# A change to a kernel

A Trainium2 kernel in Tile. Each change is traced through the code before it is run; then its result is given, and at the end why.

## The inputs

From the reference program:

~~~python
D_MODEL = 1024
BATCH = 1
SEQ = 256
DEPTH = 4
N_MIXERS = 3
D_FF = 2816
LN_EPS = 1e-5
DEEPNORM_ALPHA = (2 * DEPTH) ** 0.25
DEEPNORM_BETA = (8 * DEPTH) ** -0.25
MACARON_WEIGHT = 0.5
SSM_EXPAND = 2
SSM_D_INNER = SSM_EXPAND * D_MODEL
SSM_HEAD_DIM = 64
SSM_HEADS = SSM_D_INNER // SSM_HEAD_DIM
SSM_GROUPS = 4
SSM_HEADS_PER_GROUP = SSM_HEADS // SSM_GROUPS
SSM_D_STATE = 128
SSM_CONV = 4
SSM_CHUNK = 256
SSM_CONV_DIM = SSM_D_INNER + 2 * SSM_GROUPS * SSM_D_STATE
SSM_IN_DIM = 2 * SSM_D_INNER + 2 * SSM_GROUPS * SSM_D_STATE + SSM_HEADS
ATT_HEAD_DIM = 64
FOX_HEADS = D_MODEL // ATT_HEAD_DIM
FOX_Q_BLOCK = 128
MOBA_HEADS = D_MODEL // ATT_HEAD_DIM
MOBA_BLOCK = 256
MOBA_TOPK = 3
MOBA_Q_BLOCK = 32
N_SSM_LAYERS = (DEPTH + 2) // 3
N_FOX_LAYERS = (DEPTH + 1) // 3
N_MOBA_LAYERS = DEPTH // 3
kernel_name = 'hybrid_ssd_fox_moba_macaron_deepnorm'
~~~

The reference program's inputs, by name, type and shape:

~~~text
x: float32 [1, 256, 1024]
ffn_w_gate: float32 [4, 2, 1024, 2816]
ffn_w_up: float32 [4, 2, 1024, 2816]
ffn_w_down: float32 [4, 2, 2816, 1024]
ln_g: float32 [4, 3, 1024]
ln_b: float32 [4, 3, 1024]
ssm_w_in: float32 [2, 1024, 5152]
ssm_conv_w: float32 [2, 4, 3072]
ssm_conv_b: float32 [2, 3072]
ssm_dt_bias: float32 [2, 32]
ssm_a_log: float32 [2, 32]
ssm_d: float32 [2, 32]
ssm_norm_w: float32 [2, 2048]
ssm_w_out: float32 [2, 2048, 1024]
fox_w_in: float32 [1, 1024, 3088]
fox_b_f: float32 [1, 16]
fox_w_out: float32 [1, 1024, 1024]
moba_w_in: float32 [1, 1024, 3072]
moba_w_out: float32 [1, 1024, 1024]
~~~

## The kernel

This version passes the check below.

~~~python
from contextlib import ExitStack, nullcontext
import numpy as np
import concourse.bass as bass
from concourse import mybir
from concourse.masks import make_identity, make_lower_triangular, make_upper_triangular
F32 = mybir.dt.float32
FR = mybir.dt.float32r
BF = mybir.dt.bfloat16
AF = mybir.ActivationFunctionType
ALU = mybir.AluOpType
AX = mybir.AxisListType
PSUM = bass.MemoryType.PSUM
D = 1024
S = 256
DEPTH = 4
DFF = 2816
KT = D // 128
NC_F = DFF // 256
ALPHA = (2 * DEPTH) ** 0.25
EPS = 1e-5
NEG = -1e30
D_INNER = 2048
N_GRP = 4
HPG = 8
N_HEAD = 32
ATT_H = 16
ATT_G = 4
LAG = 2
PF = 2
WB = 5
RB = 3
SSM_ORDER = ["X0", "Z0", "X1", "Z1", "O0", "X2", "Z2", "X3", "O1", "Z3",
             "O2", "O3"]
ATT_ORDER = ["V0", "Q0", "V1", "Q1", "V2", "Q2", "V3", "Q3", "O0", "O1", "O2", "O3"]
def mixer_of(layer):
    return ("ssm", "fox", "moba")[layer % 3], layer // 3
def build(tc, x, wst, ln_g, ln_b, sm_dt, sm_rows, sm_conv, sm_nw, fx_f, fx_b, out, plan=None):
    nc = tc.nc
    ctx = ExitStack()
    cpool = ctx.enter_context(tc.tile_pool(name="const", bufs=1))
    wpool = ctx.enter_context(tc.tile_pool(name="w", bufs=WB))
    rpool = ctx.enter_context(tc.tile_pool(name="raw", bufs=RB))
    spool = ctx.enter_context(tc.tile_pool(name="s", bufs=2))
    ps_a = ctx.enter_context(tc.tile_pool(name="psa", bufs=2, space=PSUM))
    ps_g = ctx.enter_context(tc.tile_pool(name="psg", bufs=2, space=PSUM))
    ps_t = ctx.enter_context(tc.tile_pool(name="pst", bufs=2, space=PSUM))
    dpool = ctx.enter_context(tc.tile_pool(name="dram", bufs=2, space=bass.MemoryType.DRAM))
    if plan is None:
        plan = []
        for l in range(DEPTH):
            plan += [("ffn", l, 3 * l), ("mix", l, 3 * l + 1), ("ffn", l, 3 * l + 2)]
    def T():
        return ps_t.tile([128, 512], F32, name="tp")
    def G():
        return ps_g.tile([128, 512], F32, name="gu")
    def GA(n):
        return ps_a.tile([128, 512], F32, name="ga", tag=f"acc{n}")
    def tmp(cols, tag, bufs, dt=F32):
        return spool.tile([128, cols], dt, name=tag, tag=tag, bufs=bufs)
    ident = cpool.tile([128, 128], F32, name="ident")
    make_identity(nc, ident)
    mhalf = cpool.tile([128, 1], F32, name="mhalf")
    nc.vector.memset(mhalf, -0.5)
    K = {}
    def consts():
        if K:
            return
        up = tmp(128, "t1", 5)
        make_upper_triangular(nc, up, val=1.0, diag=True)
        lo = tmp(128, "t1", 5)
        make_lower_triangular(nc, lo, val=1.0, diag=False)
        K["tri"] = cpool.tile([128, 128], FR, name="tri")
        nc.vector.tensor_copy(K["tri"], up)
        K["ntri"] = cpool.tile([128, 128], FR, name="ntri")
        nc.vector.tensor_scalar_mul(K["ntri"], up, -1.0)
        K["sel"] = cpool.tile([128, 32], FR, name="sel")
        nc.vector.tensor_add(K["sel"], ident[:, 0:32], ident[:, 32:64])
        K["strict"] = cpool.tile([128, 128], FR, name="strict")
        nc.vector.tensor_copy(K["strict"], lo)
        K["idb"] = cpool.tile([128, 128], BF, name="idb")
        nc.vector.tensor_copy(K["idb"], ident)
        K["mlo"] = cpool.tile([128, 128], BF, name="mlo")
        nc.vector.tensor_scalar_mul(K["mlo"], lo, NEG)
        K["mup"] = cpool.tile([128, 128], BF, name="mup")
        nc.vector.tensor_sub(up, up, ident)
        nc.vector.tensor_scalar_mul(K["mup"], up, NEG)
    def rep4(n):
        return K["idb"].unsqueeze(1).to_broadcast([128, n, 128])
    gbs = {}
    def ln_weights(i):
        if i not in gbs:
            gb = spool.tile([128, 2, D], F32, name="gb", bufs=1)
            for k, v in enumerate((ln_g, ln_b)):
                tc.keep_in_program_order(nc.sync.dma_start(gb[:, k], v[i:i + 1, :].to_broadcast([128, D])))
            gbs[i] = gb
        return gbs[i]
    def split(raw, wh, wl):
        a = nc.scalar.activation(wh, raw, AF.Copy)
        return a, nc.vector.tensor_sub(wl, raw, wh.bitcast(F32))
    def fetch(i):
        raw = rpool.tile([128, 2048], F32, name="raw")
        n = 1 if i == 0 else 4
        rv = raw.rearrange("p (a c) -> p a c", a=4)
        for k in range(0, 4, n):
            nc.sync.dma_start(rv[:, k:k + n], wst[i][k:k + n].rearrange("a p c -> p a c"))
        return raw
    def load(i, raw=None, pin=False):
        if raw is None:
            raw = fetch(i)
        wh = wpool.tile([128, 2048], FR, name="wh")
        wl = wpool.tile([128, 2048], FR, name="wl")
        for c in range(0, 2048, 512):
            sl = slice(c, c + 512)
            ins = split(raw[:, sl], wh[:, sl], wl[:, sl])
            if pin:
                for k in ins:
                    tc.keep_in_program_order(k)
        return wh, wl
    def mm3(o, xh, xl, wh, wl, start, stop):
        nc.tensor.matmul(o, xh, wh, start=start, stop=False)
        nc.tensor.matmul(o, xh, wl, start=False, stop=False)
        nc.tensor.matmul(o, xl, wh, start=False, stop=stop)
    class St:
        pass
    def transposes(src, n):
        tp = T()
        for j in range(n):
            nc.tensor.transpose(tp[:, j * 128:(j + 1) * 128], src[:, j * 128:(j + 1) * 128], ident)
        return tp
    def to_T(st, h):
        xh = spool.tile([128, KT, 128], FR, name=f"xh{st.t}", bufs=1)
        xl = spool.tile([128, KT, 128], FR, name=f"xl{st.t}", bufs=1)
        for half in range(2):
            tp = transposes(h[:, half * 512:half * 512 + 512], 4)
            sl = slice(half * 4, half * 4 + 4)
            split(tp.rearrange("p (a b) -> p a b", a=4), xh[:, sl], xl[:, sl])
        st.xh, st.xl = xh, xl
    def init(st):
        st.h = spool.tile([128, D], F32, name=f"h{st.t}", bufs=1)
        for c in range(0, D, 512):
            nc.sync.dma_start(st.h[:, c:c + 512], x[st.t * 128:(st.t + 1) * 128, c:c + 512])
    def layer_norm(st, c, i, last):
        acc = st.acc
        with tc.high_priority():
            gb = ln_weights(i)
            r = spool.tile([128, D], F32, name="r", tag="t4", bufs=2)
            stats = spool.tile([128, 2, 6], F32, name="stats")
            for n in range(2):
                sl = slice(n * 512, n * 512 + 512)
                nc.vector.scalar_tensor_tensor(r[:, sl], acc[n], c, st.h[:, sl], op0=ALU.mult, op1=ALU.add)
                nc.vector.bn_stats(stats[:, n], r[:, sl])
            mv = spool.tile([128, 2], F32, name="mv")
            nc.vector.bn_aggr(mv, stats.rearrange("p a b -> p (a b)"))
            ve = spool.tile([128, 1], F32, name="ve")
            nc.vector.tensor_scalar_add(ve, mv[:, 1:2], EPS / ALPHA ** 2)
            rstd = spool.tile([128, 1], F32, name="rstd")
            nc.gpsimd.tensor_tensor(rstd, ve, mhalf, op=ALU.pow)
            h = spool.tile([128, D], F32, name=f"h{st.t}", bufs=1)
            for n in range(2):
                sl = slice(n * 512, n * 512 + 512)
                nc.vector.scalar_tensor_tensor(r[:, sl], r[:, sl], mv[:, 0:1], gb[:, 0, sl],
                                               op0=ALU.subtract, op1=ALU.mult)
            for n in range(2):
                sl = slice(n * 512, n * 512 + 512)
                nc.vector.scalar_tensor_tensor(h[:, sl], r[:, sl], rstd, gb[:, 1, sl], op0=ALU.mult, op1=ALU.add)
                if last:
                    nc.sync.dma_start(out[st.t * 128:(st.t + 1) * 128, sl], h[:, sl])
            st.h = h
    def down(st, ah, al, w, first, last):
        wh, wl = w
        if first:
            st.acc = [ps_a.tile([128, 512], F32, name=f"acc{n}") for n in range(2)]
        for m in range(4):
            kk, n = (m % 2, m // 2) if last else (m // 2, m % 2)
            o = kk * 1024 + n * 512
            mm3(st.acc[n], ah[:, kk], al[:, kk], wh[:, o:o + 512], wl[:, o:o + 512],
                first and kk == 0, last and kk == 1)
    def proj512(st, ps, half, w):
        wh, wl = w
        for kk in range(4):
            k = half * 4 + kk
            mm3(ps, st.xh[:, k], st.xl[:, k], wh[:, kk * 512:(kk + 1) * 512], wl[:, kk * 512:(kk + 1) * 512],
                k == 0, k == KT - 1)
    def proj256(st, ps, w):
        wh, wl = w
        for k in range(KT):
            mm3(ps[:, :256], st.xh[:, k], st.xl[:, k], wh[:, k * 256:(k + 1) * 256], wl[:, k * 256:(k + 1) * 256],
                k == 0, k == KT - 1)
    def act_split(src, n):
        tp = transposes(src, n)
        pairs = []
        for m in range(0, n, 2):
            ah = spool.tile([128, 2, 128], FR, name="ah", bufs=5)
            al = spool.tile([128, 2, 128], FR, name="al", bufs=5)
            split(tp[:, m * 128:(m + 2) * 128].rearrange("p (a b) -> p a b", a=2), ah, al)
            pairs.append((ah, al))
        return pairs
    def turn_begin(a, n):
        b = spool.tile([128, 4, n, 32], F32, name="tb", bufs=2)
        nc.vector.transpose(b.rearrange("p q k t -> p (q k t)"), a.rearrange("p (k q j) -> p q k j", k=n, q=4))
        dr = dpool.tile([128, 128 * n], F32, name="turn", bufs=4)
        nc.gpsimd.dma_start(dr, b.rearrange("p q k t -> p (q k t)"))
        aT = spool.tile([128, 4, n, 32], F32, name="aT", bufs=5)
        dv = dr.rearrange("(i f) (q c) -> q f i c", i=4, q=4)
        for q in range(4):
            nc.gpsimd.dma_start(aT[32 * q:32 * q + 32].rearrange("p i k t -> p i (k t)"), dv[q])
        return aT
    def turn_end(aT):
        ah = spool.tile([128, 2, 128], FR, name="ah", bufs=5)
        al = spool.tile([128, 2, 128], FR, name="al", bufs=5)
        v4 = lambda v: v.rearrange("p k (i t) -> p k i t", i=4)
        ins = split(aT.rearrange("p i k t -> p k i t"), v4(ah), v4(al))
        tc.keep_in_program_order(ins[0])
        return ah, al
    def ffn(st, hook):
        acts, turns = {}, {}
        for c in range(NC_F):
            gu = G()
            for half in range(2):
                w = yield
                if half and c > 1:
                    acts[c - 2] = turn_end(turns.pop(c - 2))
                proj512(st, gu, half, w)
            tail = c == NC_F - 1
            with tc.high_priority() if tail else nullcontext():
                sg = tmp(256, "t1", 5)
                nc.scalar.activation(sg, gu[:, :256], AF.Silu)
                a = tmp(256, "t1", 5)
                nc.vector.tensor_mul(a, sg, gu[:, 256:])
                if not tail:
                    turns[c] = turn_begin(a, 2)
            if c == 4 and hook is not None:
                hook()
            for d in range(c - 2, NC_F if tail else c - 1):
                if d >= 0:
                    w = yield
                    if d == NC_F - 3:
                        acts[d + 1] = turn_end(turns.pop(d + 1))
                    down(st, *acts.pop(d), w, d == 0, d == NC_F - 1)
                    if d == NC_F - 3:
                        with tc.high_priority():
                            acts[NC_F - 1] = act_split(a, 2)[0]
    def small():
        return tmp(32, "sm", 16)
    def small_split(v):
        n = v.shape[1]
        h, l = tmp(128, "dah", 2, FR), tmp(128, "dal", 2, FR)
        r = 128 // n
        split(v.unsqueeze(1).to_broadcast([128, r, n]), h.rearrange("p (r n) -> p r n", r=r),
              l.rearrange("p (r n) -> p r n", r=r))
        return h, l
    def log1p_exp(v, n):
        ab = small()
        nc.scalar.activation(ab[:, :n], v, AF.Abs)
        e = small()
        nc.scalar.activation(e[:, :n], ab[:, :n], AF.Exp, scale=-1.0)
        den = small()
        nc.vector.tensor_scalar_add(den[:, :n], e[:, :n], 2.0)
        rec = small()
        nc.vector.reciprocal(rec[:, :n], den[:, :n])
        z = small()
        nc.vector.tensor_mul(z[:, :n], e[:, :n], rec[:, :n])
        z2 = small()
        nc.vector.tensor_mul(z2[:, :n], z[:, :n], z[:, :n])
        p = small()
        nc.vector.tensor_scalar_mul(p[:, :n], z2[:, :n], 1.0 / 17)
        for m in (15, 13, 11, 9, 7, 5, 3):
            nc.vector.scalar_tensor_tensor(p[:, :n], p[:, :n], 1.0 / m, z2[:, :n], op0=ALU.add, op1=ALU.mult)
        q = small()
        nc.vector.scalar_tensor_tensor(q[:, :n], p[:, :n], 1.0, z[:, :n], op0=ALU.add, op1=ALU.mult)
        return q
    def small_proj(st, w, n, bias):
        ps = G()
        for k in range(KT):
            nc.tensor.matmul(ps[:, :2 * n], st.xh[:, k], w[:, k], start=k == 0, stop=False, skip_group_check=True)
            nc.tensor.matmul(ps[:, :n], st.xl[:, k], w[:, k, 0:n], start=False, stop=k == KT - 1,
                             skip_group_check=True)
        v = small()
        nc.vector.tensor_add(v[:, :n], ps[:, :n], bias)
        nc.vector.tensor_add(v[:, :n], v[:, :n], ps[:, n:2 * n])
        return v[:, :n]
    def rows_T(h, l, mat, tag):
        ps = T()
        nc.tensor.matmul(ps[:, :128], h, mat, start=True, stop=False)
        nc.tensor.matmul(ps[:, :128], l, mat, start=False, stop=True)
        c = tmp(128, tag, 1, FR)
        nc.scalar.activation(c, ps[:, :128], AF.Copy)
        nc.vector.tensor_sub(c[32:64], ps[32:64, :128], c[32:64].bitcast(F32))
        return c
    def sel(j):
        return bc(K["sel"][:, j:j + 1], 128)
    def small_w(src, n):
        raw = tmp(KT * n, "t1", 5)
        nc.sync.dma_start(raw, src)
        w = spool.tile([128, KT, 2 * n], FR, name="dtw", bufs=1)
        rv = raw.rearrange("p (k n) -> p k n", k=KT)
        split(rv, w[:, :, 0:n], w[:, :, n:2 * n])
        return w
    def bc(ap, n):
        return ap.to_broadcast([128, n])
    ssms = {}
    def ssm_small(j):
        if j in ssms:
            return ssms[j]
        consts()
        s = St()
        s.dt = small_w(sm_dt[j], 32)
        s.rows = tmp(96, "rows", 1)
        nc.sync.dma_start(s.rows, bc(sm_rows[j:j + 1, :], 96))
        s.conv = spool.tile([128, 24, 5], F32, name="conv", bufs=1)
        nc.sync.dma_start(s.conv, sm_conv[j])
        s.na = tmp(32, "na", 1)
        nc.scalar.activation(s.na, s.rows[:, 32:64], AF.Exp)
        nc.vector.tensor_scalar_mul(s.na, s.na, -1.0)
        s.nw = {}
        s.xb, s.cv, s.B, s.xe = {}, {}, {}, {}
        ssms[j] = s
        return s
    def norm_row(s, j, g):
        if g not in s.nw:
            s.nw[g] = tmp(512, "nw", 2)
            tc.keep_in_program_order(nc.sync.dma_start(s.nw[g], bc(sm_nw[j:j + 1, g * 512:(g + 1) * 512], 512)))
        return s.nw[g]
    def ssm(st, j):
        t = st.t
        s = ssm_small(j)
        d = St()
        def stage_dt():
            v = small_proj(st, s.dt, 32, s.rows[:, :32])
            q = log1p_exp(v, 32)
            m = small()
            nc.vector.tensor_scalar_max(m, v, 0.0)
            d.dt = tmp(32, "dt", 2)
            nc.vector.scalar_tensor_tensor(d.dt, q, 2.0, m, op0=ALU.mult, op1=ALU.add)
            da = small()
            nc.vector.tensor_mul(da, d.dt, s.na)
            d.h, d.l = small_split(da)
        def stage_cum():
            ps = T()
            nc.tensor.matmul(ps[:, :128], d.h, K["tri"], start=True, stop=False)
            nc.tensor.matmul(ps[:, :128], d.l, K["tri"], start=False, stop=True)
            cr = tmp(128, "cumr", 2)
            nc.scalar.activation(cr[:32], ps[:32, :128], AF.Copy)
            d.cum = dpool.tile([32, 128], F32, name="cums")
            nc.sync.dma_start(d.cum, cr[:32])
            ps = T()
            for n, mat in enumerate(("tri", "strict")[:2 - t]):
                nc.tensor.matmul(ps[:, n * 32:n * 32 + 32], K[mat], d.h[:, :32], start=True, stop=False)
                nc.tensor.matmul(ps[:, n * 32:n * 32 + 32], K[mat], d.l[:, :32], start=False, stop=True)
            d.ncum = tmp(32, "ncum", 2)
            nc.vector.tensor_scalar_mul(d.ncum, ps[:, :32], -1.0)
            if t == 0:
                d.de = tmp(32, "de", 1)
                nc.scalar.activation(d.de, ps[:, 32:64], AF.Exp)
                nc.vector.tensor_mul(d.de, d.de, d.dt)
            else:
                d.ec = tmp(32, "ec", 1)
                nc.scalar.activation(d.ec, ps[:, :32], AF.Exp)
        mts, xds, ahs = {}, {}, {}
        def conv(g, lo, hi):
            xb, cv = s.xb[g], s.cv[g]
            for i in range(lo, hi):
                w = s.conv[:, g * 6 + i]
                nc.scalar.activation(cv[:, i], xb[:, i, 0:S], AF.Identity, scale=w[:, 0:1], bias=w[:, 4:5])
            for i in range(lo, hi):
                w = s.conv[:, g * 6 + i]
                for k in range(1, 4):
                    nc.vector.scalar_tensor_tensor(cv[:, i], xb[:, i, k:k + S], w[:, k:k + 1], cv[:, i],
                                                   op0=ALU.mult, op1=ALU.add)
            for i in range(lo, hi, 2):
                nc.scalar.activation(cv[:, i:i + 2], cv[:, i:i + 2], AF.Silu)
        bank, cbs, zss, y1s = {}, {}, {}, {}
        mine = slice(t * 128, t * 128 + 128)
        def stage_x(g):
            if t == 0:
                s.xb[g] = spool.tile([128, 6, S + 3], F32, name="xb", tag="t4", bufs=2)
                s.cv[g] = spool.tile([128, 6, S], F32, name="cv", tag="t4", bufs=2)
                nc.gpsimd.memset(s.xb[g][:, :, 0:3], 0.0)
            xc = tmp(512, "t2", 4)
            nc.scalar.activation(xc, bank.pop(g), AF.Copy)
            tp = transposes(xc, 4)
            nc.vector.tensor_copy(s.xb[g][:, 0:4, 3 + t * 128:131 + t * 128], tp.rearrange("p (a b) -> p a b", a=4))
            if t == 1:
                conv(g, 0, 4)
        def stage_bc(g):
            bcs = tmp(256, "t1", 5)
            nc.vector.tensor_copy(bcs, bank.pop(g)[:, :256])
            tp = transposes(bcs, 2)
            nc.vector.tensor_copy(s.xb[g][:, 4:6, 3 + t * 128:131 + t * 128], tp[:, :256].rearrange("p (a b) -> p a b", a=2))
            if t == 1:
                conv(g, 4, 6)
        def stage_back(g):
            cv = s.cv[g]
            h8 = slice(g * 8, g * 8 + 8)
            tp = T()
            for k in range(4):
                nc.tensor.transpose(tp[:, k * 128:(k + 1) * 128], cv[:, k, mine], ident)
            tp8 = tp.rearrange("p (a b) -> p a b", a=8)
            def times(tag, rows, bufs):
                o = tmp(512, tag, bufs)
                nc.vector.tensor_mul(o.rearrange("p (a b) -> p a b", a=8), tp8,
                                     rows[:, h8].unsqueeze(2).to_broadcast([128, 8, 64]))
                return o
            xds[g] = (times(f"xdt{t}", d.dt, 1 + t), times("xD", s.rows[:, 64:96], 2))
            if t == 0:
                s.xe[g] = times("xe", d.de, 1)
            tp = T()
            for n in range(1 + t):
                B = cv[:, 4, mine if n == 0 else slice(0, 128)]
                nc.tensor.matmul(tp[:, n * 128:(n + 1) * 128], B, cv[:, 5, mine], start=True, stop=True)
            cb = tmp(256, "t1", 5)
            nn = (1 + t) * 128
            nc.vector.tensor_mul(cb[:, :128], tp[:, :128], K["tri"].bitcast(F32))
            if t:
                nc.scalar.activation(cb[:, 128:], tp[:, 128:256], AF.Copy)
            cbs[g] = cb
            mts[g] = []
        def stage_off(g):
            yo = G()
            nc.tensor.matmul(yo, cbs[g][:, 128:256], s.xe[g], start=True, stop=True)
            w = tmp(512, "t2", 4)
            nc.vector.tensor_mul(w.rearrange("p (a b) -> p a b", a=8), yo.rearrange("p (a b) -> p a b", a=8),
                                 d.ec[:, g * 8:g * 8 + 8].unsqueeze(2).to_broadcast([128, 8, 64]))
            xD = xds[g][1]
            nc.vector.tensor_add(xD, xD, w)
        def stage_m(g, qd):
            e = spool.tile([128, 4, 128], F32, name="mt", bufs=5)
            h0 = g * 8 + qd * 4
            row = d.cum[h0:h0 + 4, :].rearrange("h l -> (h l)").unsqueeze(0)
            nc.sync.dma_start(e.rearrange("p a b -> p (a b)"), row.to_broadcast([128, 512]))
            for h in range(4):
                nc.vector.tensor_scalar(e[:, h], e[:, h], d.ncum[:, h0 + h:h0 + h + 1], 0.0, op0=ALU.add, op1=ALU.min)
            nc.scalar.activation(e, e, AF.Exp)
            nc.vector.tensor_mul(e, e, cbs[g][:, 0:128].unsqueeze(1).to_broadcast([128, 4, 128]))
            mts[g].append(e)
        def stage_y(g):
            mt, (xd, xD) = mts.pop(g), xds.pop(g)
            y = G()
            for h in range(8):
                c64 = slice(h * 64, h * 64 + 64)
                nc.tensor.matmul(y[:, c64], mt[h // 4][:, h % 4], xd[:, c64], start=True, stop=True)
            y1s[g] = tmp(512, "t2", 4)
            nc.vector.tensor_add(y1s[g], y, xD)
        def stage_z(g):
            z = bank.pop(g)
            th = zss[g] = tmp(512, "t2", 4)
            nc.scalar.activation(th, z, AF.Silu)
        def stage_n(g):
            nw = norm_row(s, j, g)
            th, y1 = zss.pop(g), y1s[g]
            nc.vector.tensor_mul(y1, y1, th)
            ss = small()
            nc.scalar.activation(th, y1, AF.Square, accum_out=ss[:, 0:1])
            nc.vector.tensor_scalar(ss[:, 1:2], ss[:, 0:1], 1.0 / 512, EPS, op0=ALU.mult, op1=ALU.add)
            nc.gpsimd.tensor_tensor(ss[:, 2:3], ss[:, 1:2], mhalf, op=ALU.pow)
            nc.vector.scalar_tensor_tensor(y1, y1, ss[:, 2:3], nw, op0=ALU.mult, op1=ALU.mult)
        def stage_a(g):
            ahs[g] = act_split(y1s.pop(g), 4)
        pieces, post = [], {}
        def at(i, f, *a):
            post.setdefault(i, []).append((f, a))
        for it in SSM_ORDER:
            pieces += [(it[0], int(it[1]), n) for n in range(3 if it[0] == "X" else 2)]
        where = {p: i for i, p in enumerate(pieces)}
        at(where["X", 0, 1], stage_dt)
        at(where["X", 0, 2] + 1 - t, stage_cum)
        for g in range(N_GRP):
            b = where["X", g, 2]
            at(b - 1, stage_x, g)
            at(b, stage_bc, g)
            c = b + (LAG if t == 0 else 0)
            at(c + 1, stage_back, g)
            at(c + 2, stage_m, g, 0)
            at(c + 2, stage_m, g, 1)
            if t == 1:
                at(c + 2, stage_off, g)
            z = where["Z", g, 1]
            at(z, stage_z, g)
            iy = c + 3
            at(iy, stage_y, g)
            n = max(iy, z)
            at(n, stage_n, g)
            at(min(n + 1, where["O", g, 0] - 1), stage_a, g)
        first_o = where["O", 0, 0]
        for i, (kind, g, n) in enumerate(pieces):
            if (kind == "X" and n != 1) or (kind == "Z" and n == 0):
                ps = bank[g] = GA(int(kind == "Z" or n == 2)) if i < first_o else G()
            w = yield
            if kind == "O":
                down(st, *ahs[g][n], w, g == 0 and n == 0, g == 3 and n == 1)
            elif kind == "X" and n == 2:
                proj256(st, ps, w)
            else:
                proj512(st, ps, n, w)
            for f, a in post.get(i, ()):
                f(*a)
    foxs = {}
    def fox_small(j):
        if j in foxs:
            return foxs[j]
        consts()
        s = St()
        s.f = small_w(fx_f[j], 16)
        s.rows = tmp(16, "rows", 1)
        nc.sync.dma_start(s.rows, bc(fx_b[j:j + 1, :], 16))
        s.kT, s.v = {}, {}
        foxs[j] = s
        return s
    def attn(st, kind, j):
        t = st.t
        fox = kind == "fox"
        d = St()
        if fox:
            s = fox_small(j)
            def stage_f():
                v = small_proj(st, s.f, 16, s.rows)
                q = log1p_exp(v, 16)
                m = small()
                nc.vector.tensor_scalar_min(m[:, :16], v, 0.0)
                lf = small()
                nc.vector.scalar_tensor_tensor(lf[:, :16], q[:, :16], -2.0, m[:, :16], op0=ALU.mult, op1=ALU.add)
                d.h, d.l = small_split(lf[:, :16])
            def stage_cum():
                d.rows = rows_T(d.h, d.l, K["ntri"], f"rowsT{t}")
                if t == 0:
                    s.toend = rows_T(d.h, d.l, K["strict"], "rowsTe")
        else:
            key = ("m", j)
            if key not in foxs:
                consts()
                foxs[key] = St()
                foxs[key].kT, foxs[key].v = {}, {}
            s = foxs[key]
        ahs, ps_, vs, kv = {}, {}, {}, {}
        qT = spool.tile([128, 2, 128], F32, name="qT", tag="xD", bufs=2)
        bank = {}
        def stage_q(g):
            qk = tmp(512, "t2", 4)
            nc.scalar.activation(qk, bank.pop(g), AF.Copy)
            tp = transposes(qk, 4).rearrange("p (a b) -> p a b", a=4)
            kT = kv[g][:, 0:256].rearrange("p (a b) -> p a b", a=2)
            nc.vector.tensor_scalar_mul(qT, tp[:, 0:2], 0.125)
            nc.scalar.activation(kT, tp[:, 2:4], AF.Copy)
            if t == 0:
                s.kT[g] = kT
        def stage_s(g):
            kT = kv[g][:, 0:256].rearrange("p (a b) -> p a b", a=2)
            own = d.rows if fox else None
            rs = spool.tile([128, 12], F32, name="rs", bufs=4)
            parts = [(kT, 0, own)] if t == 0 else [(s.kT[g], 0, s.toend if fox else None), (kT, 128, own)]
            nk = 128 * len(parts)
            Sv = [T()[:, :2 * nk].rearrange("p (h k) -> p h k", h=2) for b in range(2)]
            for b in range(2):
                nc.tensor.matmul(Sv[b][:, :, nk - 128:nk], K["mlo"], rep4(2), start=True, stop=True,
                                 skip_group_check=True)
                if fox:
                    for i in range(2):
                        for kt, off, rows in parts:
                            nc.tensor.matmul(Sv[b][:, i, off:off + 128], sel(g * 4 + 2 * i + b), rows, start=False,
                                             stop=True, skip_group_check=True)
            for i in range(2):
                for kt, off, rows in parts:
                    for b in range(2):
                        half = slice(64 * b, 64 * b + 64)
                        nc.tensor.matmul(Sv[b][:, i, off:off + 128], qT[half, i], kt[half, i], start=False, stop=True,
                                         skip_group_check=True)
            pt = [tmp(512, "mt", 5) for b in range(1 + t)]
            for b in range(2):
                nc.vector.tensor_reduce(rs[:, 2 * b:2 * b + 2], Sv[b], axis=AX.X, op=ALU.max, negate=True)
                pv = pt[b if t else 0][:, 0 if t else b * 256:][:, :2 * nk].rearrange("p (h k) -> p h k", h=2)
                for i in range(2):
                    n = 2 * b + i
                    nc.scalar.activation(pv[:, i], Sv[b][:, i], AF.Exp, bias=rs[:, n:n + 1],
                                         accum_out=rs[:, 4 + n:5 + n])
            nc.vector.reciprocal(rs[:, 8:12], rs[:, 4:8])
            nh = 4 // (1 + t)
            for n, p in enumerate(pt):
                pv = p.rearrange("p (h k) -> p h k", h=nh)
                nc.vector.tensor_mul(pv, pv, rs[:, 8 + n * nh:8 + (n + 1) * nh].unsqueeze(2).to_broadcast(
                    [128, nh, nk]))
            ps_[g] = pt
        def stage_v(g):
            kv[g] = tmp(512, "xe" if t == 0 and g % 2 else f"xdt{t}", 1 + t)
            vs[g] = kv[g][:, 256:512]
            nc.scalar.activation(vs[g], bank.pop(("v", g))[:, :256], AF.Copy)
            if t == 0:
                s.v[g] = vs[g]
        def att(g):
            pT = []
            for p in ps_.pop(g):
                tp = transposes(p, 4)
                e = tmp(512, "mt", 5)
                if t == 0:
                    nc.vector.tensor_copy(e, tp)
                else:
                    nc.scalar.activation(e, tp, AF.Copy)
                pT.append(e)
            o = G()
            blocks = [vs[g]] if t == 0 else [s.v[g], vs[g]]
            for i in range(2):
                for kb, v in enumerate(blocks):
                    for b in range(2):
                        h = 2 * i + b
                        e = pT[b][:, (2 * i + kb) * 128:] if t else pT[0][:, h_at(h) * 128:]
                        nc.tensor.matmul(o[64 * b:64 * b + 64, i * 128:i * 128 + 128], v[:, h * 64:h * 64 + 64],
                                         e[:, :128], start=kb == 0, stop=kb == len(blocks) - 1,
                                         skip_group_check=True)
            ah = spool.tile([128, 2, 128], FR, name="ah", bufs=5)
            al = spool.tile([128, 2, 128], FR, name="al", bufs=5)
            split(o[:, :256].rearrange("p (a b) -> p a b", a=2), ah, al)
            ahs[g] = (ah, al)
        def h_at(h):
            return h % 2 * 2 + h // 2
        pieces, post = [], {}
        def at(i, f, *a):
            post.setdefault(i, []).append((f, a))
        for it in ATT_ORDER:
            pieces += [(it[0], int(it[1]), n) for n in range(2 if it[0] == "Q" else 1)]
        where = {p: i for i, p in enumerate(pieces)}
        if fox:
            at(where["Q", 0, 0], stage_f)
            at(where["Q", 0, 1] + 1, stage_cum)
        for g in range(ATT_G):
            q = where["Q", g, 1]
            at(q, stage_q, g)
            at(q + 1, stage_s, g)
            at(where["V", g, 0], stage_v, g)
            at(q + 2, att, g)
        first_o = where["O", 0, 0]
        for i, (kind, g, n) in enumerate(pieces):
            if kind == "Q" and n == 0:
                ps = bank[g] = GA(0) if i < first_o else G()
            elif kind == "V":
                ps = bank["v", g] = GA(1) if i < first_o else G()
            w = yield
            if kind == "O":
                down(st, *ahs.pop(g), w, g == 0, g == 3)
            elif kind == "V":
                proj256(st, ps, w)
            else:
                proj512(st, ps, n, w)
            for f, a in post.get(i, ()):
                f(*a)
    def stream(st):
        init(st)
        yield
        to_T(st, st.h)
        for n, (kind, l, li) in enumerate(plan):
            w = yield
            if n:
                with tc.high_priority():
                    to_T(st, st.h)
            if kind == "ffn":
                hook = None
                if st.t == 0 and n + 1 < len(plan) and plan[n + 1][0] == "mix":
                    mk, j = mixer_of(plan[n + 1][1])
                    hook = {"ssm": lambda j=j: ssm_small(j), "fox": lambda j=j: fox_small(j), "moba": consts}[mk]
                body = ffn(st, hook)
                c = 0.5 / ALPHA
            else:
                mk, j = mixer_of(l)
                body = ssm(st, j) if mk == "ssm" else attn(st, mk, j)
                c = 1.0 / ALPHA
            next(body)
            while True:
                try:
                    body.send(w)
                except StopIteration:
                    break
                w = yield
            layer_norm(st, c, li, n == len(plan) - 1)
            if st.t == 1 and n + 1 < len(plan):
                ln_weights(plan[n + 1][2])
    NP = wst.shape[0]
    sts = [St(), St()]
    W = {}
    def advance(t, i):
        if t == 0:
            for k in range(max(W, default=-1) + 1, min(i + PF, NP - 1) + 1):
                W[k] = load(k)
        try:
            gens[t].send(W[i] if t == 0 else W.pop(i))
        except StopIteration:
            pass
    for t in range(2):
        sts[t].t = t
    gens = [stream(sts[t]) for t in range(2)]
    next(gens[0])
    raw0 = fetch(0)
    next(gens[0])
    W[0] = load(0, raw0, pin=True)
    next(gens[1])
    base = 0
    for kind, l, li in plan:
        n = 3 * NC_F if kind == "ffn" else 28 if mixer_of(l)[0] == "ssm" else 16
        for s in range(n + LAG):
            if s < n:
                advance(0, base + s)
            if base == 0 and s == LAG - 1:
                next(gens[1])
            if base == 0 and s == LAG:
                ln_weights(plan[0][2])
            if s >= LAG:
                advance(1, base + s - LAG)
        base += n
    ctx.close()
def rows2(a):
    n = a.shape[0] // 256
    return a.reshape(n, 2, 128, D).transpose(0, 2, 1, 3).reshape(n, 128, 2048)
def cols512(a):
    return list(a.reshape(2, 4, 128, 512).transpose(0, 2, 1, 3).reshape(2, 128, 2048))
def cols256(a):
    return [a.reshape(KT, 128, 256).transpose(1, 0, 2).reshape(128, 2048)]
def pack_ffn(g, u, d):
    P = []
    dn = rows2(d)
    for c in range(NC_F):
        sl = slice(c * 256, c * 256 + 256)
        P += cols512(np.concatenate([g[:, sl], u[:, sl]], axis=1))
        if c > 1:
            P.append(dn[c - 2])
    return P + list(dn[NC_F - 2:])
def pack_ssm(w_in, w_out):
    P = []
    dn = rows2(w_out)
    for it in SSM_ORDER:
        g = int(it[1])
        if it[0] == "X":
            P += cols512(w_in[:, 2048 + g * 512:2048 + (g + 1) * 512])
            P += cols256(np.concatenate([w_in[:, 4096 + g * 128:4096 + (g + 1) * 128],
                                         w_in[:, 4608 + g * 128:4608 + (g + 1) * 128]], axis=1))
        elif it[0] == "Z":
            P += cols512(w_in[:, g * 512:(g + 1) * 512])
        else:
            P += [dn[2 * g], dn[2 * g + 1]]
    return P
def pack_att(w_in, w_out):
    P = []
    dn = rows2(w_out)
    for it in ATT_ORDER:
        g = int(it[1])
        sl = slice(g * 256, g * 256 + 256)
        if it[0] == "Q":
            P += cols512(np.concatenate([w_in[:, 0:D][:, sl], w_in[:, D:2 * D][:, sl]], axis=1))
        elif it[0] == "V":
            P += cols256(w_in[:, 2 * D:3 * D][:, sl])
        else:
            P.append(dn[g])
    return P
def pack_small(w):
    return np.ascontiguousarray(w.reshape(w.shape[0], KT, 128, -1).transpose(0, 2, 1, 3).reshape(w.shape[0], 128, -1))
def layout(I, plan=None):
    if plan is None:
        plan = []
        for l in range(DEPTH):
            plan += [("ffn", l, 3 * l), ("mix", l, 3 * l + 1), ("ffn", l, 3 * l + 2)]
    P = []
    for kind, l, li in plan:
        if kind == "ffn":
            h = 0 if li % 3 == 0 else 1
            P += pack_ffn(I["ffn_w_gate"][l, h], I["ffn_w_up"][l, h], I["ffn_w_down"][l, h])
            continue
        mk, j = mixer_of(l)
        if mk == "ssm":
            P += pack_ssm(I["ssm_w_in"][j], I["ssm_w_out"][j])
        else:
            P += pack_att(I[mk + "_w_in"][j], I[mk + "_w_out"][j])
    cw = np.concatenate([I["ssm_conv_w"], I["ssm_conv_b"][:, None]], axis=1)
    n = cw.shape[0]
    xs, bs, cs = cw[:, :, :2048], cw[:, :, 2048:2560], cw[:, :, 2560:]
    conv = np.concatenate([xs.reshape(n, 5, N_GRP, 512), bs.reshape(n, 5, N_GRP, 128), cs.reshape(n, 5, N_GRP, 128)],
                          axis=3)
    conv = conv.reshape(n, 5, 24, 128).transpose(0, 3, 2, 1)
    return {
        "x": I["x"].reshape(S, D),
        "w": np.stack(P).reshape(-1, 128, 4, 512).transpose(0, 2, 1, 3),
        "ln_g": I["ln_g"].reshape(3 * DEPTH, D),
        "ln_b": I["ln_b"].reshape(3 * DEPTH, D),
        "sm_dt": pack_small(I["ssm_w_in"][:, :, 5120:]),
        "sm_rows": np.concatenate([I["ssm_dt_bias"], I["ssm_a_log"], I["ssm_d"]], axis=1),
        "sm_conv": conv,
        "sm_nw": I["ssm_norm_w"],
        "fx_f": pack_small(I["fox_w_in"][:, :, 3 * D:]),
        "fx_b": I["fox_b_f"],
    }
def kernel(**inputs):
    import numpy as _np
    import concourse.bacc as _bacc
    import concourse.tile as _tile
    from concourse import mybir as _mybir
    from concourse.bass_utils import run_bass_kernel_spmd as _run
    laid = layout({k: _np.asarray(v) for k, v in inputs.items()})
    nc = _bacc.Bacc("TRN2", target_bir_lowering=False, num_devices=1, dynamic_dma_scratch_size=4096)
    arrays, args = {}, []
    for name, a in laid.items():
        a = _np.ascontiguousarray(a)
        arrays[f"in_{name}_dram"] = a
        args.append(nc.dram_tensor(f"in_{name}_dram", a.shape, _mybir.dt.from_np(a.dtype), kind="ExternalInput").ap())
    args.append(nc.dram_tensor("out_0_dram", (S, D), _mybir.dt.float32, kind="ExternalOutput").ap())
    with _tile.TileContext(nc) as tc:
        build(tc, *args)
    r = _run(nc, [arrays], core_ids=[0])
    return r.results[0]["out_0_dram"].reshape(1, S, D)
~~~

## The check

Each version is built for the chip and then run in the instruction-level simulator with its race detector on. The run must end, and the outputs must be finite and agree with the reference within bounds. A version can fail by a data race, a semaphore race, a deadlock, NaN or inf, wrong values, a read of memory that it has not written, or a refusal by the build. The simulator fills memory that was never written with NaN and refuses most reads of bytes that still belong to an earlier tile. Tile gives a tile its slot at its first write; tiles of one tag take their slots in the order in which the code first writes them, while other ready work may be reordered; a deadlock over slots is found when the kernel is built. The race detector takes semaphore waits and drains, with what follows from them, as order. Queue order serves between TensorE's matmuls and transposes, except in the row-tile case below; on another engine it does not order a compute instruction's write after an earlier compute instruction's read, whatever the distance. It also counts as data races, when nothing orders them, two engines on one PSUM bank and 32-partition quadrant, reads included; two matmuls from different row tiles of one tiling mode into one bank and quadrant; and two Pool instructions in which different Q7 cores both read or both write the same 16 partitions, the cores being counted from each operand's start partition. A wait on an engine's compute instruction covers its earlier compute instructions. Most reads of SBUF or PSUM bytes last written under another tensor's name are refused, padding included.

## Change 1, to the kernel above

~~~diff
--- before.py
+++ after.py
@@ -73,6 +73,9 @@
         nc.vector.tensor_copy(K["tri"], up)
         K["ntri"] = cpool.tile([128, 128], FR, name="ntri")
         nc.vector.tensor_scalar_mul(K["ntri"], up, -1.0)
+        K["cut"] = cpool.tile([128, 256], F32, name="cut")
+        nc.vector.tensor_copy(K["cut"][:, 0:128], up)
+        nc.vector.memset(K["cut"][:, 128:256], 1.0)
         K["sel"] = cpool.tile([128, 32], FR, name="sel")
         nc.vector.tensor_add(K["sel"], ident[:, 0:32], ident[:, 32:64])
         K["strict"] = cpool.tile([128, 128], FR, name="strict")
@@ -384,7 +387,7 @@
                 conv(g, 0, 4)
         def stage_bc(g):
             bcs = tmp(256, "t1", 5)
-            nc.vector.tensor_copy(bcs, bank.pop(g)[:, :256])
+            nc.scalar.activation(bcs, bank.pop(g)[:, :256], AF.Copy)
             tp = transposes(bcs, 2)
             nc.vector.tensor_copy(s.xb[g][:, 4:6, 3 + t * 128:131 + t * 128], tp[:, :256].rearrange("p (a b) -> p a b", a=2))
             if t == 1:
@@ -410,14 +413,12 @@
                 nc.tensor.matmul(tp[:, n * 128:(n + 1) * 128], B, cv[:, 5, mine], start=True, stop=True)
             cb = tmp(256, "t1", 5)
             nn = (1 + t) * 128
-            nc.vector.tensor_mul(cb[:, :128], tp[:, :128], K["tri"].bitcast(F32))
-            if t:
-                nc.scalar.activation(cb[:, 128:], tp[:, 128:256], AF.Copy)
+            nc.vector.tensor_mul(cb[:, :nn], tp[:, :nn], K["cut"][:, :nn])
             cbs[g] = cb
             mts[g] = []
         def stage_off(g):
             yo = G()
-            nc.tensor.matmul(yo, cbs[g][:, 128:256], s.xe[g], start=True, stop=True)
+            tc.keep_in_program_order(nc.tensor.matmul(yo, cbs[g][:, 128:256], s.xe[g], start=True, stop=True))
             w = tmp(512, "t2", 4)
             nc.vector.tensor_mul(w.rearrange("p (a b) -> p a b", a=8), yo.rearrange("p (a b) -> p a b", a=8),
                                  d.ec[:, g * 8:g * 8 + 8].unsqueeze(2).to_broadcast([128, 8, 64]))
@@ -428,17 +429,19 @@
             h0 = g * 8 + qd * 4
             row = d.cum[h0:h0 + 4, :].rearrange("h l -> (h l)").unsqueeze(0)
             nc.sync.dma_start(e.rearrange("p a b -> p (a b)"), row.to_broadcast([128, 512]))
-            for h in range(4):
-                nc.vector.tensor_scalar(e[:, h], e[:, h], d.ncum[:, h0 + h:h0 + h + 1], 0.0, op0=ALU.add, op1=ALU.min)
+            nc.vector.tensor_add(e, e, d.ncum[:, h0:h0 + 4].unsqueeze(2).to_broadcast([128, 4, 128]))
             nc.scalar.activation(e, e, AF.Exp)
-            nc.vector.tensor_mul(e, e, cbs[g][:, 0:128].unsqueeze(1).to_broadcast([128, 4, 128]))
+            nc.vector.scalar_tensor_tensor(e, e, 1.0, cbs[g][:, 0:128].unsqueeze(1).to_broadcast([128, 4, 128]),
+                                           op0=ALU.min, op1=ALU.mult)
             mts[g].append(e)
         def stage_y(g):
             mt, (xd, xD) = mts.pop(g), xds.pop(g)
             y = G()
             for h in range(8):
                 c64 = slice(h * 64, h * 64 + 64)
-                nc.tensor.matmul(y[:, c64], mt[h // 4][:, h % 4], xd[:, c64], start=True, stop=True)
+                ins = nc.tensor.matmul(y[:, c64], mt[h // 4][:, h % 4], xd[:, c64], start=True, stop=True)
+                if h == 0:
+                    tc.keep_in_program_order(ins)
             y1s[g] = tmp(512, "t2", 4)
             nc.vector.tensor_add(y1s[g], y, xD)
         def stage_z(g):
@@ -470,13 +473,14 @@
             at(b, stage_bc, g)
             c = b + (LAG if t == 0 else 0)
             at(c + 1, stage_back, g)
-            at(c + 2, stage_m, g, 0)
-            at(c + 2, stage_m, g, 1)
+            late = int(t == 1 and g < 3)
+            at(c + 2 + late, stage_m, g, 0)
+            at(c + 2 + late, stage_m, g, 1)
             if t == 1:
                 at(c + 2, stage_off, g)
             z = where["Z", g, 1]
             at(z, stage_z, g)
-            iy = c + 3
+            iy = c + 3 + late
             at(iy, stage_y, g)
             n = max(iy, z)
             at(n, stage_n, g)
~~~

### Trace

1. The hunks, in order.
- `consts`: new const tile `K["cut"]` [128,256] F32; columns 0:128 copied from `up`, columns 128:256 set to 1.0, both on VectorE.
- `stage_bc`: the PSUM-to-SBUF copy into `bcs` (tag t1) moves from VectorE to ScalarE.
- `stage_back`: one `tensor_mul` over `[:, :nn]` with `K["cut"]` replaces the masked multiply and the ScalarE copy; PSUM tag tp, SBUF tag t1.
- `stage_off`: the `yo` matmul (tag gu) is pinned in program order.
- `stage_m`: four add-and-min instructions become one `tensor_add`; the min moves after `Exp`, as min with 1.0, fused with the multiply by `cb`; tag mt.
- `stage_y`: the first matmul into `y` (tag gu) is pinned.
- Schedule: `late` moves `stage_m` and `stage_y` one piece later for t == 1, g < 3; `stage_n` and `stage_a` follow `iy`.

2. `K["cut"]`. The copy stands before `nc.vector.tensor_sub(up, up, ident)`, so it takes the triangle with its diagonal, the same values as `K["tri"]`. Both halves are written inside `consts`, which `ssm_small` calls before any `stage_back`. Growth is 256 × 4 = 1024 bytes per partition; the full SBUF total cannot be formed reliably from the printed tags, so a refusal for space stays a small open risk.

3. `stage_bc`. ScalarE reads PSUM in fp32, which is legal. The bank was written by `proj256` in columns 0:256 and has one reader. The next user of the slot waits on the tile's release.

4. `stage_back`. For t = 0, nn = 128 and `tp[:, :128]` is written by the n = 0 matmul. For t = 1, nn = 256 and both blocks are written; the second is multiplied by 1.0, which equals the old copy. One input lies in PSUM, one in SBUF. The removed ScalarE copy was the writer of `cb[:, 128:]`; `stage_off` now depends on the VectorE write of the same bytes.

5. `stage_m`, values. `e[p, h, l]` holds `cum[h, l]`, the running sum of `da = dt * na` along the chunk half, and `ncum[p, h]` is minus that sum at row p. `dt` is a softplus, so positive, and `na` is `-exp(a_log)`, so the sum falls monotonically. The exponent `cum[l] - cum[p]` is at most 0 for l ≥ p, where the upper triangle keeps it, and positive for l < p, where the mask zeroes it. The old code clamped it to 0 before `Exp`. For any x, min(exp(x), 1) equals exp(min(x, 0)), so finite cases agree.

6. Can `nc.scalar.activation(e, e, AF.Exp)` now overflow? fp32 exp overflows above about 88.7. The largest exponent is at p = 127, l = 0: the sum over 127 steps of `dt * exp(a_log)` for one head. Overflow needs a mean product above 88.7 / 127 ≈ 0.70 in any of 32 heads, in either half, in either of the two SSM layers. The lines of `setup_inputs` that draw `ssm_dt_bias` and `ssm_a_log` are not printed. Two cases bound the question. With a bias near zero, dt is near softplus(0) ≈ 0.69, and any A slightly above 1 overflows. With dt between 0.001 and 0.1 and A between 1 and 16, a head with dt = 0.07 and A = 12 gives 0.84 × 127 ≈ 107, which overflows too, and the projection term widens dt further. Across 64 heads, at least one overflow is likely.

7. What follows an overflow? The `Exp` writes +inf into `e` in the masked triangle; the Trainium skill, page "ScalarE activation tables: per-element evaluation and per-set limits", states only that large inputs select a high saturation cubic, and does not give its value for exp. The next instruction applies `op0=ALU.min` with 1.0 first: min(inf, 1.0) = 1.0, then 1.0 × 0 = 0, because `cb` is a finite product times a zero of the mask. No inf × 0 is formed, and `e` is finite before the `stage_y` matmul reads it. The output therefore stays finite and right. The inf does exist in SBUF between the two instructions, as the result of one and an input of the other. The check's text demands finite outputs and lists NaN or inf as a failure, on the way included; so the inf in `e` is the candidate failure.

8. Schedule indices. The pieces are X0 0-2, Z0 3-4, X1 5-7, Z1 8-9, O0 10-11, X2 12-14, Z2 15-16, X3 17-19, O1 20-21, Z3 22-23, O2 24-25, O3 26-27: 28 in all, matching the driver. For t = 1:
- g = 0: c = 2, back 3, off 4, m 5, y 6, z 4, n 6, a min(7, 9) = 7.
- g = 1: c = 7, back 8, off 9, m 10, y 11, z 9, n 11, a 12, O1 at 20.
- g = 2: c = 14, back 15, off 16, m 17, y 18, n 18, a 19, O2 at 24.
- g = 3: late = 0, c = 19, back 20, m and off 21, y 22, z 23, n 23, a 24, O3 at 26.
Each chain keeps back, m, y, n, a in order, and at equal indices `stage_y` is appended before `stage_n`. For t = 0 nothing moves: m at 6, 11, 18, 23 and y at 7, 12, 19, 24.

9. Tag mt, 5 slots, two tiles per group and stream. Stream 1 piece i is traced just after stream 0 piece i + 2. For g = 0: t0 m (step 6) takes two, t0 y (step 7) reads them, t1 m (piece 5, step 7) takes two, t1 y at step 8 reads them. For g = 3: t0 m at step 23, t1 m at step 23, four live, y at step 24 for both. Five slots are never exceeded.

10. Tag gu, 2 slots, from piece 10 on also used for projections. At steps 17-20: t0 X3 takes a slot at step 17, freed by `stage_x` at 18; t1 Z2 takes one at step 17, freed by `stage_z` at step 18; `yo` at step 18 is written after t1's projection, and `stage_off` is listed before `stage_z`, with t0's slot already released. Step 19: t0 `stage_bc` frees its bank, t0 `y` is freed at once, t1 X3 takes one. Step 20: t1 `y` (piece 18) takes the other and is read immediately. At step 13, t1 `y` (piece 11) meets t0 X2, released in step 13 by `stage_x`. Every reader precedes, in trace order, the write two allocations later, so the pinned matmuls close no cycle.

11. Longer lifetimes. t1 `cb` (tag t1, 5 slots) lives from step 5 to 7 for g = 0; the allocations between are one or two `bcs`/`cb` tiles. Tag xD, 2 slots: t0 g0 steps 5-7, t1 g0 steps 5-8, next at step 10. Tag t2, 4 slots: t1 `th` is held from step 6 to 8; the t2 allocations are t0 `xc` and t1 `w` before it, then t0 `y1` (7) and t1 `y1` (8). For g = 2, `th` at step 18 is followed by t0 `y1` (19), t1 `xc` (20, `stage_x` 3), t1 `y1` (20): three, and `stage_n` reads it next. t0 `y1` of step 19 is consumed at step 20. The rings hold.

12. Weighing. Slots, PSUM banks and first writes close in steps 2-4 and 8-11. The one change in behaviour is the clamp moved past `Exp`, which lets inf appear in `e` whenever a head decays by more than 88.7 over a half chunk. The following min removes it, so a pass is possible if only outputs count or the inputs are mild. The forecast is a failure by inf on the way, at the `Exp` in `stage_m`.

Verdict before the run: it produces NaN or inf (chance of passing: 40 in 100).

### Result

The version produced NaN or inf.

~~~text
NonfiniteError: dt.float32@mt_2314_set:[[512, 128], [1, 512]]_acted has 3293 nonfinite elements, 5.02471923828125%
~~~

## Why change 1 failed

Another version passed the same check. Against the failing version:

~~~diff
--- before.py
+++ after.py
@@ -350,8 +350,8 @@
             for n, mat in enumerate(("tri", "strict")[:2 - t]):
                 nc.tensor.matmul(ps[:, n * 32:n * 32 + 32], K[mat], d.h[:, :32], start=True, stop=False)
                 nc.tensor.matmul(ps[:, n * 32:n * 32 + 32], K[mat], d.l[:, :32], start=False, stop=True)
-            d.ncum = tmp(32, "ncum", 2)
-            nc.vector.tensor_scalar_mul(d.ncum, ps[:, :32], -1.0)
+            d.cums = tmp(32, "ncum", 2)
+            nc.vector.tensor_copy(d.cums, ps[:, :32])
             if t == 0:
                 d.de = tmp(32, "de", 1)
                 nc.scalar.activation(d.de, ps[:, 32:64], AF.Exp)
@@ -429,10 +429,10 @@
             h0 = g * 8 + qd * 4
             row = d.cum[h0:h0 + 4, :].rearrange("h l -> (h l)").unsqueeze(0)
             nc.sync.dma_start(e.rearrange("p a b -> p (a b)"), row.to_broadcast([128, 512]))
-            nc.vector.tensor_add(e, e, d.ncum[:, h0:h0 + 4].unsqueeze(2).to_broadcast([128, 4, 128]))
-            nc.scalar.activation(e, e, AF.Exp)
-            nc.vector.scalar_tensor_tensor(e, e, 1.0, cbs[g][:, 0:128].unsqueeze(1).to_broadcast([128, 4, 128]),
-                                           op0=ALU.min, op1=ALU.mult)
+            for h in range(4):
+                nc.scalar.activation(e[:, h], e[:, h], AF.Relu, scale=-1.0, bias=d.cums[:, h0 + h:h0 + h + 1])
+            nc.scalar.activation(e, e, AF.Exp, scale=-1.0)
+            nc.vector.tensor_mul(e, e, cbs[g][:, 0:128].unsqueeze(1).to_broadcast([128, 4, 128]))
             mts[g].append(e)
         def stage_y(g):
             mt, (xd, xD) = mts.pop(g), xds.pop(g)
~~~

In `stage_m`, `nc.vector.tensor_add(e, e, d.ncum[...])` leaves `cum[l] - cum[p]` unclamped. The running sum of `dt * na` falls, so this is positive for l < p, the masked triangle. `nc.scalar.activation(e, e, AF.Exp)` then overflows fp32 above about 88.7. The message names an `mt` tile of 128 × 512 with the suffix `_acted`, and 3293 of 65536 elements is 5.02%. `stage_m` is the place: its `Exp` writes all 512 columns of the tile, while attention's `Exp` into `mt` writes at most 256 and has the row maximum subtracted.

The rule comes from the message: an activation result must be finite when it is produced, whatever follows. The same `Exp` in the passing kernel was protected by `op1=ALU.min` with 0.0 before it.

The repair keeps `d.cums` un-negated and applies `AF.Relu` with `scale=-1.0` and that bias, giving max(0, cum[p] - cum[l]). `Exp` with `scale=-1.0` then sees an argument of at most 0. This cures the overflow and equals the original formula.

By the code, the later min with 1.0 turns inf or any large value into 1, which the mask zeroes, so likely only the checker objects (not run). The Trainium skill, page "ScalarE activation tables: per-element evaluation and per-set limits", gives no value for exp's saturation.

The trace in hindsight. Steps 6 and 7 decided it, with the right cause: the clamp moved past `Exp`. Step 6 rested on a guess at the unprinted `setup_inputs`; the result confirms the overflow. It also settles step 12's doubt that a pass was possible "if only outputs count", and step 2's space risk, since the kernel built and ran.

Step 11 is false in "t1 `xc` (20, `stage_x` 3), t1 `y1` (20): three". At piece 18 the order is `stage_y`, `stage_n`, then `stage_x`, so two t2 tiles intervene; the ring still holds. Step 7 also reads "on the way included" into the check's text, which says only "NaN or inf"; that part comes from the message. The trace named no second fault.

To carry over. When a change moves a clamp from before `Exp` to after it, bound the largest exponent over the masked elements too: above about 88.7 the fp32 result is inf, and the simulator refuses it at the activation even if the next instruction removes it.
